# A change to a kernel

A Trainium2 kernel in Tile for eight cores. Each change is traced through the code before it is run; then its result is given, and at the end why.

## The inputs

From the reference program:

~~~python
D_MODEL = 2048
BATCH = 1
SEQ = 512
DEPTH = 1
MEM_LEN = 256
HEAD_DIM = 128
N_CONV_GROUPS = 4
CONV_W = N_CONV_GROUPS * HEAD_DIM
CONV_K = 31
N_FOX_HEADS = 8
FOX_W = N_FOX_HEADS * HEAD_DIM
N_MEM_HEADS = 4
MEM_W = N_MEM_HEADS * HEAD_DIM
MIX_W = CONV_W + FOX_W + MEM_W
Q_BLOCK = 128
EPS = 1e-6
FORGET_BIAS_INIT = 2.0
SPLITS = (
    CONV_W,
    2 * CONV_W,
    3 * CONV_W,
    3 * CONV_W + FOX_W,
    3 * CONV_W + 2 * FOX_W,
    3 * CONV_W + 3 * FOX_W,
    3 * CONV_W + 3 * FOX_W + N_FOX_HEADS,
    3 * CONV_W + 4 * FOX_W + N_FOX_HEADS,
    3 * CONV_W + 4 * FOX_W + N_FOX_HEADS + MEM_W,
)
D_IN = 3 * CONV_W + 4 * FOX_W + N_FOX_HEADS + 2 * MEM_W
kernel_name = "hybrid_conformer_fox_memory_layer"
_drawn_inputs = setup_float32
def setup_float32(seed: int = 0) -> dict:
    key = jax.random.key(0)
    ks = jax.random.split(key, 16)
    n = jax.random.normal
    f32 = jnp.float32
    return {
        "x": n(ks[0], (BATCH, SEQ, D_MODEL), f32),
        "mem": n(ks[1], (BATCH, MEM_LEN, D_MODEL), f32),
        "norm_g": 1.0 + 0.05 * n(ks[2], (DEPTH, D_MODEL), f32),
        "mem_norm_g": 1.0 + 0.05 * n(ks[3], (DEPTH, D_MODEL), f32),
        "w_in": n(ks[4], (DEPTH, D_MODEL, D_IN), f32) * D_MODEL ** -0.5,
        "b_f": FORGET_BIAS_INIT + 0.1 * n(ks[5], (DEPTH, N_FOX_HEADS), f32),
        "conv_w": n(ks[6], (DEPTH, CONV_K, CONV_W), f32) * CONV_K ** -0.5,
        "conv_b": 0.02 * n(ks[7], (DEPTH, CONV_W), f32),
        "conv_ln_g": 1.0 + 0.05 * n(ks[8], (DEPTH, CONV_W), f32),
        "conv_ln_b": 0.02 * n(ks[9], (DEPTH, CONV_W), f32),
        "w_conv_pw": n(ks[10], (DEPTH, CONV_W, CONV_W), f32) * CONV_W ** -0.5,
        "w_mem_kv": n(ks[11], (DEPTH, D_MODEL, 2 * MEM_W), f32) * D_MODEL ** -0.5,
        "w_out": n(ks[12], (DEPTH, MIX_W, D_MODEL), f32) * MIX_W ** -0.5,
        "final_g": 1.0 + 0.05 * n(ks[13], (D_MODEL,), f32),
    }
def setup_float32(seed=0):
    import zlib
    import numpy as np
    out = dict(_drawn_inputs(seed))
    spreads = {}
    factors = {'norm_g': 2.746,
     'mem_norm_g': 8.0,
     'b_f': 52.72,
     'conv_b': 7.977,
     'conv_ln_g': 5.575,
     'conv_ln_b': 36.416}
    for name, (base, spread) in spreads.items():
        noise = np.random.default_rng([zlib.crc32(name.encode()), seed]).standard_normal(out[name].shape)
        drawn = base * np.exp(spread * noise) if base else spread * noise
        out[name] = __import__('jax').numpy.asarray(drawn.astype(out[name].dtype))
    for name, factor in factors.items():
        out[name] = (out[name] * factor).astype(out[name].dtype)
    return out
def setup_inputs():
    return {k: jnp.asarray(v).astype(jnp.bfloat16) for k, v in setup_float32(0).items()}
~~~

## The kernel

This version passes the check below. Lines that stand in the diff are not repeated here, as marked.

~~~python
from concourse import mybir
import concourse.bass as bass
BF = mybir.dt.bfloat16
F32 = mybir.dt.float32
ALU = mybir.AluOpType
ACTF = mybir.ActivationFunctionType
AX = mybir.AxisListType
EPS = 1e-6
AXES = ("core_a", "core_b", "hbm")
GROUPS = [list(range(8))]
S, D = 512, 2048
KT = 16
NEG = -1e30
QSCALE = 128.0 ** -0.5
def input_shard_spec():
    return {
        "mem": (None, AXES, None),
        "conv_w": (None, None, AXES),
        "conv_b": (None, AXES),
        "w_out": (None, None, AXES),
        "final_g": (AXES,),
    }
def kernel(tc, ins, outs):
    nc = tc.nc
    out = outs[0]
# ... lines 26 to 31 stand in the diff
        tc.psum_pool(name="pp", bufs=2) as pp,
# ... lines 33 to 354 stand in the diff
~~~

## The check

Each version is built for the chip and then run in the instruction-level simulator with its race detector on. The run must end, and the outputs must be finite and agree with the reference within bounds. A version can fail by a data race, a semaphore race, a deadlock, NaN or inf, wrong values, a read of memory that it has not written, or a refusal by the build. The simulator fills memory that was never written with NaN and refuses most reads of bytes that still belong to an earlier tile. Tile gives a tile its slot at its first write; tiles of one tag take their slots in the order in which the code first writes them, while other ready work may be reordered; a deadlock over slots is found when the kernel is built. The race detector takes semaphore waits and drains, with what follows from them, as order. Queue order serves between TensorE's matmuls and transposes, except in the row-tile case below; on another engine it does not order a compute instruction's write after an earlier compute instruction's read, whatever the distance. It also counts as data races, when nothing orders them, two engines on one PSUM bank and 32-partition quadrant, reads included; two matmuls from different row tiles of one tiling mode into one bank and quadrant; and two Pool instructions in which different Q7 cores both read or both write the same 16 partitions, the cores being counted from each operand's start partition. A wait on an engine's compute instruction covers its earlier compute instructions. Most reads of SBUF or PSUM bytes last written under another tensor's name are refused, padding included.

## Change 1, to the kernel above

~~~diff
--- before.py
+++ after.py
@@ -26,6 +26,7 @@
     x, mem, w_in = ins["x"], ins["mem"], ins["w_in"]
     V, A, P, T, SP = nc.vector, nc.scalar, nc.gpsimd, nc.tensor, nc.sync
     pid = nc.partition_id()
+    SYNC = mybir.DependencyInfo(mybir.DependencyClass.Sync, mybir.DependencyReason.DATA)
     with (
         tc.sbuf_pool(name="sb", bufs=1) as sb,
         tc.sbuf_pool(name="wk", bufs=2) as wk,
@@ -33,322 +34,415 @@
         tc.psum_pool(name="pm", bufs=4) as pm,
         tc.psum_pool(name="pz", bufs=1) as pz,
     ):
-        xT = [sb.tile([128, 8, 8, 64], BF, name=f"xT{i}", tag=f"xT{i}") for i in range(2)]
-        memT = [sb.tile([128, 8, 8, 32], BF, name=f"memT{i}", tag=f"memT{i}") for i in range(2)]
-        u_all = sb.tile([128, 4, 64], BF, name="u_all")
-        cg_all = sb.tile([128, 4, 64], BF, name="cg_all")
-        yf_all = sb.tile([128, 8, 512], BF, name="yf_all")
-        yc_all = sb.tile([128, 4, 8, 64], BF, name="yc_all")
-        ym_all = sb.tile([128, 4, 512], BF, name="ym_all")
-        z_all = [sb.tile([128, 8, 258], BF, name=f"z_all{b}", tag=f"z_all{b}") for b in range(4)]
-        shared = [xT[0], xT[1], memT[0], memT[1], u_all, cg_all, yf_all, yc_all, ym_all] + z_all
-        xm = sb.tile([96, D], BF, name="xm")
-        SP.dma_start(out=xm[0:64, :], in_=x[0, bass.ds(pid * 64, 64), :])
-        A.dma_start(out=xm[64:96, :], in_=mem[0, :, :])
-        gg = sb.tile([32, 128], BF, name="gg")
-        A.dma_start(out=gg[0:16, :], in_=ins["norm_g"][0, :].rearrange("(j p) -> j p", p=128))
-        A.dma_start(out=gg[16:32, :], in_=ins["mem_norm_g"][0, :].rearrange("(j p) -> j p", p=128))
-        def wslice(eng, dst, col, n, w=w_in):
-            eng.dma_start(out=dst, in_=w[0, :, bass.ds(col, n)].rearrange("(j p) c -> p j c", p=128))
-        w_ab = sb.tile([128, KT, 128], BF, name="w_ab")
-        w_q = sb.tile([128, KT, 128], BF, name="w_q")
-        w_k = sb.tile([128, KT, 128], BF, name="w_k")
-        w_v = sb.tile([128, KT, 130], BF, name="w_v")
-        w_fg = sb.tile([128, KT, 128], BF, name="w_fg")
-        w_mq = sb.tile([128, KT, 128], BF, name="w_mq")
-        w_gt = sb.tile([128, KT, 128], BF, name="w_gt")
-        w_mk = sb.tile([128, KT, 128], BF, name="w_mk")
-        w_mv = sb.tile([128, KT, 64], BF, name="w_mv")
-        hm = pid // 2
-        wslice(SP, w_ab[:, :, 0:64], pid * 64, 64)
-        wslice(SP, w_ab[:, :, 64:128], pid * 64 + 512, 64)
-        cw = sb.tile([16, 128], BF, name="cw")
-        V.memset(cw[:], 0.0)
-        cwf = ins["conv_w"][:].flatten()
-        P.dma_start(out=cw[0:15, :], in_=cwf[0:1920].rearrange("(j c) -> j c", c=128))
-        P.dma_start(out=cw[15:16, 0:64], in_=cwf[1920:1984].rearrange("(j c) -> j c", c=64))
-        wslice(SP, w_q[:], pid * 128 + 1536, 128)
-        wslice(SP, w_k[:], pid * 128 + 2560, 128)
-        wslice(SP, w_v[:, :, 0:128], pid * 128 + 3584, 128)
-        wslice(P, w_v[:, :, 128:129], pid + 4608, 1)
-        wslice(SP, w_mk[:], hm * 128, 128, ins["w_mem_kv"])
-        wslice(SP, w_mv[:], pid * 64 + 512, 64, ins["w_mem_kv"])
-        wslice(SP, w_fg[:], pid * 128 + 4616, 128)
-        wslice(SP, w_mq[:], hm * 128 + 5640, 128)
-        wslice(SP, w_gt[:, :, 0:64], pid * 64 + 6152, 64)
-        wslice(SP, w_gt[:, :, 64:128], pid * 64 + 1024, 64)
-        bf_t = sb.tile([128, 1], BF, name="bf_t")
-        P.dma_start(out=bf_t[:], in_=ins["b_f"][0:1, bass.ds(pid, 1)].to_broadcast([128, 1]))
-        cb_t = sb.tile([64, 1], BF, name="cb_t")
-        P.dma_start(out=cb_t[:], in_=ins["conv_b"][0, :].rearrange("(c o) -> c o", o=1))
-        lng = sb.tile([128, 8], BF, name="lng")
-        P.dma_start(out=lng[:, 0:4], in_=ins["conv_ln_g"][0, :].rearrange("(p c) -> p c", c=4))
-        P.dma_start(out=lng[:, 4:8], in_=ins["conv_ln_b"][0, :].rearrange("(p c) -> p c", c=4))
-        w_pw = sb.tile([128, 4, 512], BF, name="w_pw")
-        SP.dma_start(out=w_pw[:], in_=ins["w_conv_pw"][0, :, :].rearrange("(p c) o -> p c o", c=4))
-        w_o = sb.tile([128, 16, 256], BF, name="w_o")
-        wo = ins["w_out"]
-        SP.dma_start(out=w_o[:, 0:8, :], in_=wo[0, 512:1536, :].rearrange("(r p) c -> p r c", p=128))
-        SP.dma_start(out=w_o[:, 8:12, :], in_=wo[0, 0:512, :].rearrange("(p r) c -> p r c", r=4))
-        SP.dma_start(out=w_o[:, 12:16, :], in_=wo[0, 1536:2048, :].rearrange("(p r) c -> p r c", r=4))
-        x_res = sb.tile([128, 4, 256], BF, name="x_res")
-        SP.dma_start(out=x_res[:], in_=x[0, :, bass.ds(pid * 256, 256)].rearrange("(b p) c -> p b c", p=128))
-        gf = sb.tile([128, 256], BF, name="gf")
-        SP.dma_start(out=gf[:], in_=ins["final_g"][:].rearrange("(o c) -> o c", o=1).to_broadcast([128, 256]))
-        ident = sb.tile([128, 128], BF, name="ident")
+        def st(shape, dt, name):
+            return sb.tile(shape, dt, name=name, tag=name)
+        def pmt(shape, dt, name):
+            return pm.tile(shape, dt, name=name, tag="pm")
+        xT = [st([128, 8, 8, 64], BF, f"xT{i}") for i in range(2)]
+        r_all = st([128, 8, 64], F32, "r_all")
+        memT = [st([128, 8, 8, 32], BF, f"memT{i}") for i in range(2)]
+        u_all = st([128, 4, 64], BF, "u_all")
+        cg_all = st([128, 4, 64], BF, "cg_all")
+        yf_all = st([128, 8, 512], BF, "yf_all")
+        yc_all = st([128, 4, 8, 64], BF, "yc_all")
+        ym_all = [st([128, 4, 256], BF, f"ym_all{i}") for i in range(2)]
+        z_all = [st([128, 8, 258], BF, f"z_all{b}") for b in range(4)]
+        shared = [*xT, r_all, *memT, u_all, cg_all, yf_all, yc_all, *ym_all, *z_all]
+        ident = st([128, 128], BF, "ident")
         P.memset(ident[:], 0.0)
         P.affine_select(out=ident[:], in_=ident[:], pattern=[[-1, 128]], compare_op=ALU.not_equal,
                         fill=1.0, base=0, channel_multiplier=1)
-        id32 = sb.tile([128, 128], F32, name="id32")
+        id32 = st([128, 128], F32, "id32")
         V.tensor_copy(id32[:], ident[:])
-        cmask = sb.tile([128, 128], BF, name="cmask")
-        P.memset(cmask[:], 0.0)
-        P.affine_select(out=cmask[:], in_=cmask[:], pattern=[[-1, 128]], compare_op=ALU.is_ge,
-                        fill=NEG, base=0, channel_multiplier=1)
-        e2 = sb.tile([128, 64], BF, name="e2")
-        V.tensor_copy(e2[0:64, :], ident[0:64, 0:64])
-        V.tensor_copy(e2[64:128, :], ident[64:128, 64:128])
-        mhalf = sb.tile([128, 1], F32, name="mhalf")
+        ones64 = st([64, 128], F32, "ones64")
+        V.memset(ones64[:], 1.0)
+        mhalf = st([64, 1], F32, "mhalf")
         V.memset(mhalf[:], -0.5)
-        ones_m = sb.tile([128, 128], BF, name="ones_m")
-        V.memset(ones_m[:], 1.0)
-        ones32 = sb.tile([1, 512], F32, name="ones32")
-        V.memset(ones32[:], 1.0)
-        U2 = sb.tile([128, 544], BF, name="U2")
-        P.memset(U2[:], 0.0)
-        sq = sb.tile([96, D], BF, name="sq")
-        ss2 = sb.tile([96, 2], F32, name="ss2")
-        A.activation(sq[:, 0:1152], xm[:, 0:1152], ACTF.Square, accum_out=ss2[:, 0:1])
-        V.tensor_tensor_reduce(out=sq[:, 1152:D], in0=xm[:, 1152:D], in1=xm[:, 1152:D], scale=1.0, scalar=0.0,
-                               op0=ALU.mult, op1=ALU.add, accum_out=ss2[:, 1:2])
-        rs = sb.tile([96, 1], F32, name="rs")
-        V.tensor_tensor(out=rs[:], in0=ss2[:, 0:1], in1=ss2[:, 1:2], op=ALU.add)
-        V.tensor_scalar(rs[:], rs[:], D * EPS, None, ALU.add)
-        P.tensor_tensor(out=rs[:], in0=rs[:], in1=mhalf[0:96, :], op=ALU.pow)
-        xs = sb.tile([96, D], BF, name="xs")
-        for hf in range(2):
-            c = slice(hf * 1024, hf * 1024 + 1024)
-            V.tensor_scalar(xs[:, c], xm[:, c], rs[:, 0:1], float(D) ** 0.5, ALU.mult, ALU.mult)
-        ps_g = pm.tile([128, 48], BF, name="ps_g", tag="pm")
-        T.transpose(ps_g[:, 0:32], gg[:], ident[0:32, 0:32])
-        T.transpose(ps_g[:, 32:48], cw[:], ident[0:16, 0:16])
-        gT = sb.tile([128, 48], F32, name="gT")
-        V.tensor_copy(gT[:], ps_g[:])
-        taps = sb.tile([128, 16, 64], BF, name="taps")
-        P.tensor_tensor(out=taps[:], in0=e2[:].unsqueeze(1).to_broadcast([128, 16, 64]),
-                        in1=gT[:, 32:48].unsqueeze(2).to_broadcast([128, 16, 64]), op=ALU.mult)
-        xg = [sb.tile([128, 8, 64], BF, name=f"xg{i}", tag=f"xg{i}") for i in range(2)]
-        mg = [sb.tile([128, 8, 32], BF, name=f"mg{i}", tag=f"mg{i}") for i in range(2)]
-        for hf in range(2):
-            ps_t = pm.tile([128, 8, 96], BF, name="ps_t", tag="pm")
-            for jj in range(8):
-                j = hf * 8 + jj
-                T.transpose(ps_t[:, jj, :], xs[:, j * 128:(j + 1) * 128], ident[0:96, 0:96])
-            V.tensor_tensor(out=xg[hf][:], in0=ps_t[:, :, 0:64],
-                            in1=gT[:, hf * 8:hf * 8 + 8].unsqueeze(2).to_broadcast([128, 8, 64]), op=ALU.mult)
-            V.tensor_tensor(out=mg[hf][:], in0=ps_t[:, :, 64:96],
-                            in1=gT[:, 16 + hf * 8:24 + hf * 8].unsqueeze(2).to_broadcast([128, 8, 32]), op=ALU.mult)
-        with tc.collective(replica_groups=GROUPS, shared_outs=[t[:] for t in shared], sems=13) as cc:
+        xr = st([64, D], BF, "xr")
+        SP.dma_start(out=xr[:], in_=x[0, bass.ds(pid * 64, 64), :])
+        gg = st([32, 128], BF, "gg")
+        A.dma_start(out=gg[0:16, :], in_=ins["norm_g"][0, :].rearrange("(j p) -> j p", p=128))
+        A.dma_start(out=gg[16:32, :], in_=ins["mem_norm_g"][0, :].rearrange("(j p) -> j p", p=128))
+        mr = st([32, D], BF, "mr")
+        A.dma_start(out=mr[:], in_=mem[0, :, :])
+        late = []
+        def wslice(dst, col, n, w=w_in, hold=True):
+            i = SP.dma_start(out=dst, in_=w[0, :, bass.ds(col, n)].rearrange("(j p) c -> p j c", p=128))
+            if hold:
+                late.append(i)
+        def load(dst, src):
+            late.append(SP.dma_start(out=dst, in_=src))
+        w_ab = st([128, KT, 128], BF, "w_ab")
+        w_q = st([128, KT, 128], BF, "w_q")
+        w_k = st([128, KT, 128], BF, "w_k")
+        w_v = st([128, KT, 130], BF, "w_v")
+        w_fg = st([128, KT, 128], BF, "w_fg")
+        w_mq = st([128, KT, 128], BF, "w_mq")
+        w_gt = st([128, KT, 128], BF, "w_gt")
+        w_mk = st([128, KT, 128], BF, "w_mk")
+        w_mv = st([128, KT, 64], BF, "w_mv")
+        cw = st([16, 128], BF, "cw")
+        V.memset(cw[:], 0.0)
+        w_pw = st([128, 4, 512], BF, "w_pw")
+        w_o = st([128, 16, 256], BF, "w_o")
+        x_res = st([128, 4, 256], BF, "x_res")
+        gf = st([128, 256], BF, "gf")
+        bf_t = st([128, 1], BF, "bf_t")
+        cb_t = st([64, 1], BF, "cb_t")
+        lng = st([128, 8], BF, "lng")
+        hm = pid // 2
+        wo = ins["w_out"]
+        cwf = ins["conv_w"][:].flatten()
+        wslice(w_ab[:, :, 0:64], pid * 64, 64, hold=False)
+        wslice(w_ab[:, :, 64:128], pid * 64 + 512, 64, hold=False)
+        wslice(w_q[:], pid * 128 + 1536, 128)
+        load(cw[0:15, :], cwf[0:1920].rearrange("(j c) -> j c", c=128))
+        load(cw[15:16, 0:64], cwf[1920:1984].rearrange("(j c) -> j c", c=64))
+        wslice(w_k[:], pid * 128 + 2560, 128)
+        load(cb_t[:], ins["conv_b"][0, :].rearrange("(c o) -> c o", o=1))
+        wslice(w_v[:, :, 128:129], pid + 4608, 1)
+        wslice(w_v[:, :, 0:128], pid * 128 + 3584, 128)
+        load(bf_t[:], ins["b_f"][0:1, bass.ds(pid, 1)].to_broadcast([128, 1]))
+        wslice(w_fg[:], pid * 128 + 4616, 128)
+        wslice(w_gt[:, :, 0:64], pid * 64 + 6152, 64)
+        wslice(w_gt[:, :, 64:128], pid * 64 + 1024, 64)
+        load(lng[:, 0:4], ins["conv_ln_g"][0, :].rearrange("(p c) -> p c", c=4))
+        load(lng[:, 4:8], ins["conv_ln_b"][0, :].rearrange("(p c) -> p c", c=4))
+        load(w_pw[:], ins["w_conv_pw"][0, :, :].rearrange("(p c) o -> p c o", c=4))
+        wslice(w_mk[:], hm * 128, 128, ins["w_mem_kv"])
+        wslice(w_mv[:], pid * 64 + 512, 64, ins["w_mem_kv"])
+        wslice(w_mq[:], hm * 128 + 5640, 128)
+        load(w_o[:, 0:8, :], wo[0, 512:1536, :].rearrange("(r p) c -> p r c", p=128))
+        load(w_o[:, 8:12, :], wo[0, 0:512, :].rearrange("(p r) c -> p r c", r=4))
+        load(w_o[:, 12:16, :], wo[0, 1536:2048, :].rearrange("(p r) c -> p r c", r=4))
+        load(x_res[:], x[0, :, bass.ds(pid * 256, 256)].rearrange("(b p) c -> p b c", p=128))
+        load(gf[:], ins["final_g"][:].rearrange("(o c) -> o c", o=1).to_broadcast([128, 256]))
+        with (
+            tc.collective(replica_groups=GROUPS, shared_outs=[t[:] for t in shared], sems=len(shared)) as cc,
+            tc.manual_schedule(engines={mybir.EngineType.PE}),
+        ):
             sems = list(cc.sems)
             def bcast(dst, src, **kw):
                 sem = sems.pop(0)
                 inc = cc.remote_dma_broadcast_einops(dst, src, remote_sem=sem, **kw)
                 cc.wait_inc(sem, inc, acquire=[dst])
-            bcast(xT[0][:], xg[0][:], repeat="R p j f -> S p j R f")
-            bcast(xT[1][:], xg[1][:], repeat="R p j f -> S p j R f")
-            bcast(memT[0][:], mg[0][:], repeat="R p j f -> S p j R f")
-            bcast(memT[1][:], mg[1][:], repeat="R p j f -> S p j R f")
+            ps_g = pmt([128, 32], BF, "ps_g")
+            T.transpose(ps_g[:], gg[:], ident[0:32, 0:32])
+            gT = st([128, 32], F32, "gT")
+            V.tensor_copy(gT[:], ps_g[:])
+            ps_t = [pmt([128, 8, 64], BF, f"ps_t{i}") for i in range(2)]
+            xg = [st([128, 8, 64], BF, f"xg{i}") for i in range(2)]
+            for hf in range(2):
+                for jj in range(8):
+                    j = hf * 8 + jj
+                    T.transpose(ps_t[hf][:, jj, :], xr[:, j * 128:(j + 1) * 128], ident[0:64, 0:64])
+                ev = V.tensor_tensor(out=xg[hf][:], in0=ps_t[hf][:],
+                                     in1=gT[:, hf * 8:hf * 8 + 8].unsqueeze(2).to_broadcast([128, 8, 64]), op=ALU.mult)
+                bcast(xT[hf][:], xg[hf][:], repeat="R p j f -> S p j R f")
+            for i in late:
+                tc.add_manual_dep(i.ins, ev.ins.name, SYNC, reason="x goes first")
+            def rstd(src, n, nm):
+                sqj = st([n, D], BF, "sq" + nm)
+                ss = st([n, 1], F32, "ss" + nm)
+                A.activation(sqj[:], src[:], ACTF.Square, accum_out=ss[:])
+                V.tensor_scalar(ss[:], ss[:], 1.0 / D, EPS, ALU.mult, ALU.add)
+                r = st([n, 1], F32, "r" + nm)
+                P.tensor_tensor(out=r[:], in0=ss[:], in1=mhalf[0:n, :], op=ALU.pow)
+                return r
+            rx = rstd(xr, 64, "x")
+            dg = st([64, 64], F32, "dg")
+            V.tensor_scalar(dg[:], id32[0:64, 0:64], rx[:, 0:1], None, ALU.mult)
+            ps_r = pmt([128, 64], F32, "ps_r")
+            T.matmul(ps_r[:], lhsT=ones64[:], rhs=dg[:], start=True, stop=True)
+            rl_ = st([128, 64], F32, "rl_")
+            V.tensor_copy(rl_[:], ps_r[:])
+            bcast(r_all[:], rl_[:], repeat="R p f -> S p R f")
+            R = r_all[:].rearrange("p r f -> p (r f)")
+            cmask = st([128, 128], BF, "cmask")
+            P.memset(cmask[:], 0.0)
+            P.affine_select(out=cmask[:], in_=cmask[:], pattern=[[-1, 128]], compare_op=ALU.is_ge,
+                            fill=NEG, base=0, channel_multiplier=1)
+            e2 = st([128, 64], BF, "e2")
+            V.tensor_copy(e2[0:64, :], ident[0:64, 0:64])
+            V.tensor_copy(e2[64:128, :], ident[64:128, 64:128])
+            ones_m = st([128, 128], BF, "ones_m")
+            V.memset(ones_m[:], 1.0)
+            ones32 = st([1, 512], F32, "ones32")
+            V.memset(ones32[:], 1.0)
+            U2 = st([128, 544], BF, "U2")
+            V.memset(U2[:], 0.0)
             def xk(j):
                 return xT[j // 8][:, j % 8, :, :]
-            def proj(w):
-                ps = pp.tile([128, 8, 64], F32, name="ps_proj", tag="pp")
-                for j in range(KT):
+            def proj(w, name, lo=0, hi=KT, ps=None):
+                if ps is None:
+                    ps = pp.tile([128, 8, 64], F32, name=name, tag="pp")
+                for j in range(lo, hi):
                     T.matmul(ps[:], lhsT=w[:, j, :], rhs=xk(j), start=(j == 0), stop=(j == KT - 1))
+                return ps
+            def flat(ps):
                 return ps[:].rearrange("p r f -> p (r f)")
-            ps = proj(w_ab)
-            th = sb.tile([64, 512], F32, name="th")
-            A.activation(th[:], ps[64:128, :], ACTF.Tanh, scale=0.5)
-            V.scalar_tensor_tensor(out=U2[0:64, 30:542], in0=th[:], scalar=1.0, in1=ps[0:64, :], op0=ALU.add, op1=ALU.mult)
+            def gate(ps, name, dt):
+                g = st([128, 512], F32, "g" + name)
+                V.tensor_tensor(out=g[:], in0=flat(ps), in1=R, op=ALU.mult)
+                t = st([128, 512], F32, "t" + name)
+                A.activation(t[:], g[:], ACTF.Tanh, scale=0.5)
+                s_ = st([128, 512], dt, "s" + name)
+                V.scalar_tensor_tensor(out=s_[:], in0=t[:], scalar=1.0, in1=g[:], op0=ALU.add, op1=ALU.mult)
+                return s_
+            ps = proj(w_ab, "ps_ab")
+            ab = st([128, 512], F32, "ab")
+            V.tensor_tensor(out=ab[:], in0=flat(ps), in1=R, op=ALU.mult)
+            th = st([64, 512], F32, "th")
+            A.activation(th[:], ab[64:128, :], ACTF.Tanh, scale=0.5)
+            V.scalar_tensor_tensor(out=U2[0:64, 30:542], in0=th[:], scalar=1.0, in1=ab[0:64, :], op0=ALU.add, op1=ALU.mult)
             V.tensor_copy(U2[64:128, 29:541], U2[0:64, 30:542])
-            ps = proj(w_q)
-            qT = sb.tile([128, 512], BF, name="qT")
-            A.activation(qT[:], ps, ACTF.Copy, scale=QSCALE)
-            ps = proj(w_k)
-            kT = sb.tile([128, 512], BF, name="kT")
-            V.tensor_copy(kT[:], ps)
-            ps_c = pm.tile([128, 256], F32, name="ps_c", tag="pm")
+            ps_rc = pmt([128, 4], F32, "ps_rc")
+            for b in range(4):
+                T.transpose(ps_rc[:, b:b + 1], r_all[0:1, 2 * b:2 * b + 2, :].rearrange("p r f -> p (r f)"), id32[0:1, 0:1])
+            rcol = st([128, 4], F32, "rcol")
+            V.tensor_copy(rcol[:], ps_rc[:])
+            rm = rstd(mr, 32, "m")
+            ms = st([32, D], F32, "ms")
+            A.activation(ms[:], mr[:], ACTF.Copy, scale=rm[:, 0:1])
+            ps = proj(w_q, "ps_q")
+            qT = st([128, 512], BF, "qT")
+            V.scalar_tensor_tensor(out=qT[:], in0=flat(ps), scalar=QSCALE, in1=R, op0=ALU.mult, op1=ALU.mult)
+            ps_mt = pmt([128, 16, 32], F32, "ps_mt")
+            for j in range(KT):
+                T.transpose(ps_mt[:, j, :], ms[:, j * 128:(j + 1) * 128], id32[0:32, 0:32])
+            mg = [st([128, 8, 32], BF, f"mg{i}") for i in range(2)]
+            for hf in range(2):
+                V.tensor_tensor(out=mg[hf][:], in0=ps_mt[:, hf * 8:hf * 8 + 8, :],
+                                in1=gT[:, 16 + hf * 8:24 + hf * 8].unsqueeze(2).to_broadcast([128, 8, 32]), op=ALU.mult)
+                bcast(memT[hf][:], mg[hf][:], repeat="R p j f -> S p j R f")
+            ps_cw = pmt([128, 16], BF, "ps_cw")
+            T.transpose(ps_cw[:], cw[:], ident[0:16, 0:16])
+            cwT = st([128, 16], F32, "cwT")
+            V.tensor_copy(cwT[:], ps_cw[:])
+            taps = st([128, 16, 64], BF, "taps")
+            V.tensor_tensor(out=taps[:], in0=e2[:].unsqueeze(1).to_broadcast([128, 16, 64]),
+                            in1=cwT[:].unsqueeze(2).to_broadcast([128, 16, 64]), op=ALU.mult)
+            ps = proj(w_k, "ps_k")
+            kT = st([128, 512], BF, "kT")
+            V.tensor_tensor(out=kT[:], in0=flat(ps), in1=R, op=ALU.mult)
+            ps_c = pmt([128, 256], F32, "ps_c")
             for jj in range(16):
                 for h in range(2):
                     T.matmul(ps_c[h * 64:(h + 1) * 64, :], lhsT=taps[:, jj, :], rhs=U2[:, 2 * jj + h * 256:2 * jj + h * 256 + 256],
                              start=(jj == 0), stop=(jj == 15))
-            cb32 = sb.tile([64, 1], F32, name="cb32")
+            cb32 = st([64, 1], F32, "cb32")
             V.tensor_copy(cb32[:], cb_t[:])
-            u_c = sb.tile([64, 512], BF, name="u_c")
+            u_c = st([64, 512], BF, "u_c")
             for h in range(2):
                 V.tensor_scalar(u_c[:, h * 256:(h + 1) * 256], ps_c[h * 64:(h + 1) * 64, :], 0.5, cb32[:, 0:1], ALU.mult, ALU.add)
             bcast(u_all[:], u_c[:], rearrange="R (a b) (S f) -> S (R a) b f", sizes={"a": 16, "b": 4, "f": 64})
-            v_sb = sb.tile([128, 4, 128], BF, name="v_sb")
-            fz = sb.tile([128, 4], F32, name="fz")
+            v_sb = st([128, 4, 128], BF, "v_sb")
+            fz = st([128, 4], F32, "fz")
+            bf32 = st([128, 1], F32, "bf32")
+            V.tensor_copy(bf32[:], bf_t[:])
             for hb in range(2):
-                ps_v = pm.tile([128, 2, 129], F32, name="ps_v", tag="pm")
+                ps_v = pz.tile([128, 2, 129], F32, name=f"ps_v{hb}", tag=f"pz{hb}")
                 for bb in range(2):
                     b = hb * 2 + bb
                     for j in range(KT):
-                        T.matmul(ps_v[:, bb, :], lhsT=xT[j // 8][:, j % 8, 2 * b:2 * b + 2, :].rearrange("p r f -> p (r f)"), rhs=w_v[:, j, 0:129],
-                                 start=(j == 0), stop=(j == KT - 1))
-                A.activation(v_sb[:, 2 * hb:2 * hb + 2, :], ps_v[:, :, 0:128], ACTF.Copy)
-                V.tensor_scalar(fz[:, 2 * hb:2 * hb + 2], ps_v[:, :, 128], 1.0, None, ALU.mult)
-            bf32 = sb.tile([128, 1], F32, name="bf32")
-            V.tensor_copy(bf32[:], bf_t[:])
+                        T.matmul(ps_v[:, bb, :], lhsT=xT[j // 8][:, j % 8, 2 * b:2 * b + 2, :].rearrange("p r f -> p (r f)"),
+                                 rhs=w_v[:, j, 0:129], start=(j == 0), stop=(j == KT - 1))
+                V.tensor_tensor(out=fz[:, 2 * hb:2 * hb + 2], in0=ps_v[:, :, 128], in1=rcol[:, 2 * hb:2 * hb + 2], op=ALU.mult)
+                for bb in range(2):
+                    b = hb * 2 + bb
+                    A.activation(v_sb[:, b, :], ps_v[:, bb, 0:128], ACTF.Copy, scale=rcol[:, b:b + 1])
             V.tensor_scalar(fz[:], fz[:], bf32[:, 0:1], None, ALU.add)
-            nz = sb.tile([128, 4], F32, name="nz")
-            V.tensor_scalar(nz[:], fz[:], -1.0, None, ALU.mult)
-            na = sb.tile([128, 4], F32, name="na")
-            V.tensor_tensor(out=na[:], in0=nz[:], in1=fz[:], op=ALU.min)
-            ee = sb.tile([128, 4], F32, name="ee")
+            na = st([128, 4], F32, "na")
+            V.scalar_tensor_tensor(out=na[:], in0=fz[:], scalar=-1.0, in1=fz[:], op0=ALU.mult, op1=ALU.min)
+            ee = st([128, 4], F32, "ee")
             A.activation(ee[:], na[:], ACTF.Exp)
-            ln = sb.tile([128, 4], F32, name="ln")
+            ln = st([128, 4], F32, "ln")
             A.activation(ln[:], ee[:], ACTF.Ln, bias=1.0)
-            lf = sb.tile([128, 4], F32, name="lf")
+            lf = st([128, 4], F32, "lf")
             V.scalar_tensor_tensor(out=lf[:], in0=fz[:], scalar=0.0, in1=ln[:], op0=ALU.min, op1=ALU.subtract)
-            ps_f = pm.tile([1, 512], F32, name="ps_f", tag="pm")
-            for b in range(4):
-                T.transpose(ps_f[:, b * 128:(b + 1) * 128], lf[:, b:b + 1], id32[:])
-            crow = sb.tile([1, 512], F32, name="crow")
-            V.tensor_tensor_scan(out=crow[:], data0=ones32[:], data1=ps_f[:], initial=0.0, op0=ALU.mult, op1=ALU.add)
-            ps_b = pm.tile([128, 512], F32, name="ps_b", tag="pm")
-            T.matmul(ps_b[:], lhsT=ones32[:, 0:128], rhs=crow[:], start=True, stop=True)
-            cbc = sb.tile([128, 512], F32, name="cbc")
-            A.activation(cbc[:], ps_b[:], ACTF.Copy)
-            PT = sb.tile([128, 4, 512], BF, name="PT")
-            nm = sb.tile([128, 4], F32, name="nm")
-            rl = sb.tile([128, 4], F32, name="rl")
-            for qb in range(4):
-                n = (qb + 1) * 128
-                ps_s = pm.tile([128, 512], F32, name="ps_s", tag="pm")
-                T.matmul(ps_s[:, 0:n], lhsT=qT[:, qb * 128:n], rhs=kT[:, 0:n], start=True, stop=False)
-                T.matmul(ps_s[:, qb * 128:n], lhsT=ident[:], rhs=cmask[:], start=False, stop=True)
-                s_sb = wk.tile([128, 512], F32, name="s_sb", tag="s_sb")
-                V.tensor_tensor(out=s_sb[:, 0:n], in0=ps_s[:, 0:n], in1=cbc[:, 0:n], op=ALU.subtract)
-                V.reduce_max(nm[:, qb:qb + 1], s_sb[:, 0:n], axis=AX.X, negate=True)
-                pe = wk.tile([128, 512], BF, name="pe", tag="pe")
-                A.activation(pe[:, 0:n], s_sb[:, 0:n], ACTF.Exp, bias=nm[:, qb:qb + 1], accum_out=rl[:, qb:qb + 1])
-                V.reciprocal(rl[:, qb:qb + 1], rl[:, qb:qb + 1])
-                V.tensor_scalar(pe[:, 0:n], pe[:, 0:n], rl[:, qb:qb + 1], 0.5, ALU.mult, ALU.mult)
-                ps_p = pm.tile([128, 4, 128], BF, name="ps_p", tag="pm")
-                for kb in range(qb + 1):
-                    T.transpose(ps_p[:, kb, :], pe[:, kb * 128:(kb + 1) * 128], ident[:])
-                V.tensor_copy(PT[:, 0:qb + 1, qb * 128:n], ps_p[:, 0:qb + 1, :])
-            ps_o = pm.tile([128, 512], F32, name="ps_o", tag="pm")
-            for qb in range(4):
-                for kb in range(qb + 1):
-                    T.matmul(ps_o[:, qb * 128:(qb + 1) * 128], lhsT=v_sb[:, kb, :], rhs=PT[:, kb, qb * 128:(qb + 1) * 128],
-                             start=(kb == 0), stop=(kb == qb))
-            ps = proj(w_fg)
-            tg = sb.tile([128, 512], F32, name="tg")
-            A.activation(tg[:], ps, ACTF.Tanh, scale=0.5)
-            sg = sb.tile([128, 512], F32, name="sg")
-            V.scalar_tensor_tensor(out=sg[:], in0=tg[:], scalar=1.0, in1=ps, op0=ALU.add, op1=ALU.mult)
-            y_f = sb.tile([128, 512], BF, name="y_f")
-            V.tensor_tensor(out=y_f[:], in0=sg[:], in1=ps_o[:], op=ALU.mult)
-            bcast(yf_all[:], y_f[:], repeat="R p f -> S p R f")
-            ps = proj(w_gt)
-            tg2 = sb.tile([128, 512], F32, name="tg2")
-            A.activation(tg2[:], ps, ACTF.Tanh, scale=0.5)
-            sg2 = sb.tile([128, 512], BF, name="sg2")
-            V.scalar_tensor_tensor(out=sg2[:], in0=tg2[:], scalar=1.0, in1=ps, op0=ALU.add, op1=ALU.mult)
-            bcast(cg_all[:], sg2[64:128, :], rearrange="R (a b) (S f) -> S (R a) b f", sizes={"a": 16, "b": 4, "f": 64})
-            ps_m = pm.tile([128, 128], F32, name="ps_m", tag="pm")
+            ps = proj(w_fg, "ps_fg", 0, 8)
+            ps_m = pmt([128, 128], F32, "ps_m")
             for c in range(4):
                 T.matmul(ps_m[:, 0:64], lhsT=ones_m[:], rhs=u_all[:, c, :], start=(c == 0), stop=(c == 3))
-            ud = sb.tile([128, 4, 64], F32, name="ud")
-            mu = sb.tile([128, 64], F32, name="mu")
+            ud = st([128, 4, 64], F32, "ud")
+            mu = st([128, 64], F32, "mu")
             V.tensor_scalar(mu[:], ps_m[:, 0:64], -1.0 / 512, None, ALU.mult)
             V.tensor_tensor(out=ud[:], in0=u_all[:], in1=mu[:].unsqueeze(1).to_broadcast([128, 4, 64]), op=ALU.add)
-            usq = sb.tile([128, 4, 64], BF, name="usq")
+            usq = st([128, 4, 64], BF, "usq")
             V.tensor_tensor(out=usq[:], in0=ud[:], in1=ud[:], op=ALU.mult)
+            proj(w_fg, "ps_fg", 8, KT, ps)
             for c in range(4):
                 T.matmul(ps_m[:, 64:128], lhsT=ones_m[:], rhs=usq[:, c, :], start=(c == 0), stop=(c == 3))
-            rv = sb.tile([128, 64], F32, name="rv")
+            sg = gate(ps, "fg", F32)
+            rv = st([128, 64], F32, "rv")
             V.tensor_scalar(rv[:], ps_m[:, 64:128], 1.0 / 512, EPS, ALU.mult, ALU.add)
             A.activation(rv[:], rv[:], ACTF.Ln)
             A.activation(rv[:], rv[:], ACTF.Exp, scale=-0.5)
             V.tensor_tensor(out=ud[:], in0=ud[:], in1=rv[:].unsqueeze(1).to_broadcast([128, 4, 64]), op=ALU.mult)
-            ln32 = sb.tile([128, 8], F32, name="ln32")
+            ln32 = st([128, 8], F32, "ln32")
             V.tensor_copy(ln32[:], lng[:])
             V.tensor_tensor(out=ud[:], in0=ud[:], in1=ln32[:, 0:4].unsqueeze(2).to_broadcast([128, 4, 64]), op=ALU.mult)
             V.tensor_tensor(out=ud[:], in0=ud[:], in1=ln32[:, 4:8].unsqueeze(2).to_broadcast([128, 4, 64]), op=ALU.add)
-            ut = sb.tile([128, 4, 64], F32, name="ut")
+            ut = st([128, 4, 64], F32, "ut")
             A.activation(ut[:], ud[:], ACTF.Tanh, scale=0.5)
-            us = sb.tile([128, 4, 64], BF, name="us")
+            us = st([128, 4, 64], BF, "us")
             V.scalar_tensor_tensor(out=us[:], in0=ut[:], scalar=1.0, in1=ud[:], op0=ALU.add, op1=ALU.mult)
-            ps_w = pm.tile([128, 4, 64], F32, name="ps_w", tag="pm")
+            ps_f = pmt([1, 512], F32, "ps_f")
+            for b in range(4):
+                T.transpose(ps_f[:, b * 128:(b + 1) * 128], lf[:, b:b + 1], id32[:])
+            crow = st([1, 512], F32, "crow")
+            V.tensor_tensor_scan(out=crow[:], data0=ones32[:], data1=ps_f[:], initial=0.0, op0=ALU.mult, op1=ALU.add)
+            PT = st([128, 4, 512], BF, "PT")
+            nm = st([128, 4], F32, "nm")
+            rl = st([128, 4], F32, "rl")
+            cbc = st([128, 512], F32, "cbc")
+            pes = [None] * 4
+            def scores(qb):
+                n = (qb + 1) * 128
+                ps_s = pmt([128, 512], F32, f"ps_s{qb}")
+                T.matmul(ps_s[:, 0:n], lhsT=qT[:, qb * 128:n], rhs=kT[:, 0:n], start=True, stop=False)
+                T.matmul(ps_s[:, qb * 128:n], lhsT=ident[:], rhs=cmask[:], start=False, stop=True)
+                s_sb = wk.tile([128, 512], F32, name="s_sb", tag="s_sb")
+                V.tensor_tensor_reduce(out=s_sb[:, 0:n], in0=ps_s[:, 0:n], in1=cbc[:, 0:n], scale=1.0, scalar=-3.0e38,
+                                       op0=ALU.subtract, op1=ALU.max, accum_out=nm[:, qb:qb + 1])
+                V.tensor_scalar(nm[:, qb:qb + 1], nm[:, qb:qb + 1], -1.0, None, ALU.mult)
+                pe = wk.tile([128, 512], BF, name="pe", tag="pe", bufs=4)
+                A.activation(pe[:, 0:n], s_sb[:, 0:n], ACTF.Exp, bias=nm[:, qb:qb + 1], accum_out=rl[:, qb:qb + 1])
+                V.reciprocal(rl[:, qb:qb + 1], rl[:, qb:qb + 1])
+                V.tensor_scalar(pe[:, 0:n], pe[:, 0:n], rl[:, qb:qb + 1], 0.5, ALU.mult, ALU.mult)
+                pes[qb] = pe
+            def probsT(qb):
+                n = (qb + 1) * 128
+                ps_p = pmt([128, 4, 128], BF, f"ps_p{qb}")
+                for kb in range(qb + 1):
+                    T.transpose(ps_p[:, kb, :], pes[qb][:, kb * 128:(kb + 1) * 128], ident[:])
+                V.tensor_copy(PT[:, 0:qb + 1, qb * 128:n], ps_p[:, 0:qb + 1, :])
+            ps = proj(w_gt, "ps_gt", 0, 6)
+            ps_b = pmt([128, 512], F32, "ps_b")
+            T.matmul(ps_b[:], lhsT=ones64[0:1, :], rhs=crow[:], start=True, stop=True)
+            A.activation(cbc[:], ps_b[:], ACTF.Copy)
+            proj(w_gt, "ps_gt", 6, KT, ps)
+            sg2 = gate(ps, "gt", BF)
+            bcast(cg_all[:], sg2[64:128, :], rearrange="R (a b) (S f) -> S (R a) b f", sizes={"a": 16, "b": 4, "f": 64})
+            scores(0)
+            scores(1)
+            ps_w = pmt([128, 4, 64], F32, "ps_w")
             for co in range(4):
                 for ci in range(4):
                     T.matmul(ps_w[:, co, :], lhsT=w_pw[:, ci, co::4], rhs=us[:, ci, :], start=(ci == 0), stop=(ci == 3))
-            y_c = sb.tile([128, 4, 64], BF, name="y_c")
+            y_c = st([128, 4, 64], BF, "y_c")
             V.scalar_tensor_tensor(out=y_c[:], in0=ps_w[:], scalar=0.25, in1=cg_all[:], op0=ALU.mult, op1=ALU.mult)
             bcast(yc_all[:], y_c[:], repeat="R p c f -> S p c R f")
             ps = pp.tile([128, 8, 32], F32, name="ps_mk", tag="pp")
             for j in range(KT):
                 T.matmul(ps[:], lhsT=w_mk[:, j, :], rhs=memT[j // 8][:, j % 8, :, :], start=(j == 0), stop=(j == KT - 1))
-            mkT = sb.tile([128, 256], BF, name="mkT")
-            V.tensor_copy(mkT[:], ps[:].rearrange("p r f -> p (r f)"))
+            mkT = st([128, 256], BF, "mkT")
+            V.tensor_copy(mkT[:], flat(ps))
+            probsT(0)
+            scores(2)
             ps = pp.tile([128, 2, 64], F32, name="ps_mv", tag="pp")
             for mb in range(2):
                 for j in range(KT):
-                    T.matmul(ps[:, mb, :], lhsT=memT[j // 8][:, j % 8, 4 * mb:4 * mb + 4, :].rearrange("p r f -> p (r f)"), rhs=w_mv[:, j, :], start=(j == 0), stop=(j == KT - 1))
-            mv = sb.tile([128, 2, 64], BF, name="mv")
+                    T.matmul(ps[:, mb, :], lhsT=memT[j // 8][:, j % 8, 4 * mb:4 * mb + 4, :].rearrange("p r f -> p (r f)"),
+                             rhs=w_mv[:, j, :], start=(j == 0), stop=(j == KT - 1))
+            mv = st([128, 2, 64], BF, "mv")
             V.tensor_copy(mv[:], ps[:])
-            ps = proj(w_mq)
-            mqT = sb.tile([128, 512], BF, name="mqT")
-            A.activation(mqT[:], ps, ACTF.Copy, scale=QSCALE)
-            PTm = sb.tile([128, 2, 512], BF, name="PTm")
-            nm2 = sb.tile([128, 4], F32, name="nm2")
-            rl2 = sb.tile([128, 4], F32, name="rl2")
-            for hb in range(2):
-                ps_s = pm.tile([128, 2, 256], F32, name="ps_s2", tag="pm")
+            probsT(1)
+            scores(3)
+            ps = proj(w_mq, "ps_mq", 0, 8)
+            probsT(2)
+            proj(w_mq, "ps_mq", 8, KT, ps)
+            mqT = st([128, 512], BF, "mqT")
+            V.scalar_tensor_tensor(out=mqT[:], in0=flat(ps), scalar=QSCALE, in1=R, op0=ALU.mult, op1=ALU.mult)
+            probsT(3)
+            ps_o = pmt([128, 512], F32, "ps_o")
+            for qb in range(4):
+                for kb in range(qb + 1):
+                    T.matmul(ps_o[:, qb * 128:(qb + 1) * 128], lhsT=v_sb[:, kb, :], rhs=PT[:, kb, qb * 128:(qb + 1) * 128],
+                             start=(kb == 0), stop=(kb == qb))
+            y_f = st([128, 512], BF, "y_f")
+            V.tensor_tensor(out=y_f[:], in0=sg[:], in1=ps_o[:], op=ALU.mult)
+            bcast(yf_all[:], y_f[:], repeat="R p f -> S p R f")
+            nm2 = st([128, 4], F32, "nm2")
+            rl2 = st([128, 4], F32, "rl2")
+            PTm = [st([128, 2, 256], BF, f"PTm{i}") for i in range(2)]
+            y_m = [st([64, 256], BF, f"y_m{i}") for i in range(2)]
+            ps_z = [pz.tile([128, 2, 256], F32, name=f"ps_z{i}", tag=f"pz{i}") for i in range(2)]
+            pe2 = [None] * 4
+            def mscores(hb):
+                ps_s = pmt([128, 2, 256], F32, f"ps_ms{hb}")
                 for bb in range(2):
                     qb = 2 * hb + bb
                     T.matmul(ps_s[:, bb, :], lhsT=mqT[:, qb * 128:(qb + 1) * 128], rhs=mkT[:], start=True, stop=True)
                 V.reduce_max(nm2[:, 2 * hb:2 * hb + 2], ps_s[:], axis=AX.X, negate=True)
-                ps_p = pm.tile([128, 2, 2, 128], BF, name="ps_p2", tag="pm")
                 for bb in range(2):
                     qb = 2 * hb + bb
-                    pe = wk.tile([128, 256], BF, name="pe2", tag="pe2")
+                    pe = wk.tile([128, 256], BF, name="pe2", tag="pe2", bufs=4)
                     A.activation(pe[:], ps_s[:, bb, :], ACTF.Exp, bias=nm2[:, qb:qb + 1], accum_out=rl2[:, qb:qb + 1])
                     V.reciprocal(rl2[:, qb:qb + 1], rl2[:, qb:qb + 1])
                     V.tensor_scalar(pe[:], pe[:], rl2[:, qb:qb + 1], 0.5, ALU.mult, ALU.mult)
+                    pe2[qb] = pe
+            def mprobs(hb):
+                ps_p = pmt([128, 2, 2, 128], BF, f"ps_mp{hb}")
+                for bb in range(2):
                     for mb in range(2):
-                        T.transpose(ps_p[:, mb, bb, :], pe[:, mb * 128:(mb + 1) * 128], ident[:])
-                V.tensor_copy(PTm[:, :, hb * 256:(hb + 1) * 256], ps_p[:].rearrange("p m b q -> p m (b q)"))
-            ps_om = pm.tile([64, 512], F32, name="ps_om", tag="pm")
-            for mb in range(2):
-                T.matmul(ps_om[:], lhsT=mv[:, mb, :], rhs=PTm[:, mb, :], start=(mb == 0), stop=(mb == 1))
-            y_m = sb.tile([64, 512], BF, name="y_m")
-            V.tensor_tensor(out=y_m[:], in0=sg2[0:64, :], in1=ps_om[:], op=ALU.mult)
-            bcast(ym_all[:], y_m[:], repeat="R (a b) f -> S (R a) b f", sizes={"a": 16, "b": 4})
-            ps_z = [pz.tile([128, 2, 256], F32, name=f"ps_z{i}", tag=f"pz{i}") for i in range(2)]
-            for b in range(4):
-                pzb = ps_z[b // 2][:, b % 2, :]
+                        T.transpose(ps_p[:, mb, bb, :], pe2[2 * hb + bb][:, mb * 128:(mb + 1) * 128], ident[:])
+                V.tensor_copy(PTm[hb][:], ps_p[:].rearrange("p m b q -> p m (b q)"))
+            def mout(hb):
+                ps_om = pmt([64, 256], F32, f"ps_om{hb}")
+                for mb in range(2):
+                    T.matmul(ps_om[:], lhsT=mv[:, mb, :], rhs=PTm[hb][:, mb, :], start=(mb == 0), stop=(mb == 1))
+                V.tensor_tensor(out=y_m[hb][:], in0=sg2[0:64, hb * 256:(hb + 1) * 256], in1=ps_om[:], op=ALU.mult)
+                bcast(ym_all[hb][:], y_m[hb][:], repeat="R (a b) f -> S (R a) b f", sizes={"a": 16, "b": 4})
+            def zfox(b):
                 for r in range(8):
-                    T.matmul(pzb, lhsT=yf_all[:, r, b * 128:(b + 1) * 128], rhs=w_o[:, r, :], start=(r == 0), stop=False)
+                    T.matmul(ps_z[b // 2][:, b % 2, :], lhsT=yf_all[:, r, b * 128:(b + 1) * 128], rhs=w_o[:, r, :],
+                             start=False, stop=False)
+            def zconv(b):
                 for c in range(4):
-                    T.matmul(pzb, lhsT=yc_all[:, c, 2 * b:2 * b + 2, :].rearrange("p r f -> p (r f)"), rhs=w_o[:, 8 + c, :], start=False, stop=False)
+                    T.matmul(ps_z[b // 2][:, b % 2, :], lhsT=yc_all[:, c, 2 * b:2 * b + 2, :].rearrange("p r f -> p (r f)"),
+                             rhs=w_o[:, 8 + c, :], start=(c == 0), stop=False)
+            def zmem(b):
                 for c in range(4):
-                    T.matmul(pzb, lhsT=ym_all[:, c, b * 128:(b + 1) * 128], rhs=w_o[:, 12 + c, :], start=False, stop=(c == 3))
+                    T.matmul(ps_z[b // 2][:, b % 2, :], lhsT=ym_all[b // 2][:, c, (b % 2) * 128:(b % 2) * 128 + 128],
+                             rhs=w_o[:, 12 + c, :], start=False, stop=(c == 3))
+            def zout(b):
                 zf = wk.tile([128, 256], F32, name="zf", tag="zf")
-                V.tensor_tensor(out=zf[:], in0=pzb, in1=x_res[:, b, :], op=ALU.add)
+                V.tensor_tensor(out=zf[:], in0=ps_z[b // 2][:, b % 2, :], in1=x_res[:, b, :], op=ALU.add)
                 zs = wk.tile([128, 258], BF, name="zs", tag="zs", bufs=4)
                 zj = wk.tile([128, 256], F32, name="zj", tag="zj")
                 A.activation(zj[:], zf[:], ACTF.Square, accum_out=zs[:, 256:258].bitcast(F32))
                 V.tensor_tensor(out=zs[:, 0:256], in0=zf[:], in1=gf[:], op=ALU.mult)
                 bcast(z_all[b][:].bitcast(mybir.dt.int32), zs[:].bitcast(mybir.dt.int32), repeat="R p f -> S p R f")
+            mscores(0)
+            zconv(0)
+            zconv(1)
+            mscores(1)
+            zconv(2)
+            zconv(3)
+            mprobs(0)
+            mout(0)
+            mprobs(1)
+            mout(1)
+            zfox(0)
+            zfox(1)
+            zmem(0)
+            zout(0)
+            zmem(1)
+            zout(1)
+            zfox(2)
+            zmem(2)
+            zout(2)
+            zfox(3)
+            zmem(3)
+            zout(3)
+            mh2 = st([128, 1], F32, "mh2")
+            V.memset(mh2[:], -0.5)
             for b in range(4):
-                st = wk.tile([128, 1], F32, name="st", tag="st")
-                V.reduce_sum(st[:], z_all[b][:, :, 256:258].bitcast(F32).rearrange("p r o -> p (r o)"), axis=AX.X)
-                V.tensor_scalar(st[:], st[:], D * EPS, None, ALU.add)
-                P.tensor_tensor(out=st[:], in0=st[:], in1=mhalf[:], op=ALU.pow)
+                s1 = wk.tile([128, 1], F32, name="s1", tag="s1")
+                V.reduce_sum(s1[:], z_all[b][:, :, 256:258].bitcast(F32).rearrange("p r o -> p (r o)"), axis=AX.X)
+                V.tensor_scalar(s1[:], s1[:], 1.0 / D, EPS, ALU.mult, ALU.add)
+                P.tensor_tensor(out=s1[:], in0=s1[:], in1=mh2[:], op=ALU.pow)
                 ob = wk.tile([128, 8, 256], BF, name="ob", tag="ob", bufs=4)
-                V.tensor_scalar(ob[:], z_all[b][:, :, 0:256], st[:, 0:1], float(D) ** 0.5, ALU.mult, ALU.mult)
+                V.tensor_scalar(ob[:], z_all[b][:, :, 0:256], s1[:, 0:1], None, ALU.mult)
                 SP.dma_start(out=out[0, b * 128:(b + 1) * 128, :], in_=ob[:].rearrange("p r c -> p (r c)"))
~~~

### Trace

1. The diff, hunk by hunk.
 - `SYNC` is added, a dependency descriptor.
 - Tiles go through `st` and `pmt`. `r_all` is new, `ym_all` splits in two, and `sems=len(shared)`.
 - The loads on the Pool queue move to the SP queue, and most loads are collected in `late`, tied by `add_manual_dep` to `ev`.
 - x is broadcast unnormalised. The row scale `r` goes out as `r_all` and is applied after the projections (`R`, `rcol`).
 - mem is normalised in `ms`, F32, and transposed into `ps_mt`.
 - `ps_v` moves to tags `pz0`/`pz1`, which `ps_z` reuses.
 - `scores`, `probsT`, `mscores`, `mprobs` and `mout` are interleaved with projections. PE runs under `manual_schedule`.
 - The output product is split into `zconv`, `zfox`, `zmem`, `zout` with new `start` flags. The `st` statistic becomes `s1`.

2. Semaphores. `shared` holds xT 2, r_all 1, memT 2, u_all, cg_all, yf_all, yc_all (4), ym_all 2, z_all 4, which is 15. The calls of `bcast` are xT 2, r 1, mem 2, u 1, cg 1, yc 1, yf 1, ym 2, z 4, also 15. `sems.pop(0)` never runs dry and each broadcast has its own semaphore.

3. Does `late` form a cycle? `ev` at hf=1 reads `ps_t[1]` and `gT`. These come from `xr` (first SP load), `gg` (Activation queue) and `ident`; none is in `late`. The two `w_ab` loads are unheld and precede the held ones. With the held loads following `ev`, no path returns to them. The builder's treatment of an edge whose target is traced later is not printed; nothing visible opposes it.

4. PSUM space. Tag `pp` has 2 banks, `pm` 4, `pz0` and `pz1` one each: 8 in all. `ps_mt` is 16*32*4 = 2048 bytes, exactly one bank; `ps_v` is 2*129*4 = 1032; `ps_z` is 2*256*4 = 2048, one bank for two row blocks. It fits.

5. Does tag `pm` deadlock with PE order fixed? The first-write order is g, t0, t1, r, rc, mt, cw, c, m, f, b, s0, s1, w, p0, s2, p1, s3, p2, p3, o, ms0, ms1, mp0, om0, mp1, om1. For each tile it is enough that those four or more places earlier are released.
 - First: four places before `ps_rc` is `ps_g`, freed by the copy to `gT`.
 - Middle: four places before `ps_s1` is `ps_m`, whose last read is the `rv` operation, fed by PE work already issued. Four places before `ps_s3` is `ps_w`, read by `y_c`, which needs `cg_all`, sent before `scores(0)`.
 - Last: four places before `ps_om0` is `ps_o`, read by `y_f`, and four before `ps_om1` is `ps_ms1`, read by the Exp of `mscores(1)`.
 
 All releases depend on earlier PE work, so no cycle appears. `pe` and `pe2` have four buffers each: `pe2` for four live tiles, `pe` for at most two.

6. Tag `pz`. `ps_z` objects are created early but take the slot at the first `zconv` write. `ps_v0` and `ps_v1` are last read by the `fz` product and the `v_sb` copies, all earlier than those matmuls. Within `ps_v`, bb=0 finishes all 16 matmuls before bb=1 starts, and nothing accumulates into bb=0 afterwards, so the second start does no harm.

7. Are the moved scales right? `dg` is diag(r), so `ones64` times it gives r along the free axis in every partition: `ps_r[p, f] = r_f`. `r_all` flattened is 512 tokens. `rcol[:, b]` transposes a [1, 128] row of it into tokens on partitions, matching `ps_v` rows. Both `v_sb` and `fz` use it, `fz` before the bias. `R` multiplies ab, q, k, fg, gt and mq. The power carries `1.0 / D` and EPS, so no sqrt(D) factor is missing.

8. Operands. `th` at partition 0 and `ab[0:64]` both start in quadrant 0. Pool instructions touch only SBUF (`ss`, `mhalf`, `mh2`, masks). `tensor_tensor_reduce` has one PSUM input, `ps_s`, and one SBUF input. `cbc` is written by the Activation copy before `scores(0)`. `cw` is memset before its loads. The column of `w_v` beyond 129 is never read.

9. `ps_m` holds two groups in one bank: columns 0:64 and then 64:128. The first group finishes before the second's start clears bits, and its data stay readable. Is that safe? Yes: no later matmul adds into 0:64, and Tile serialises engines on a bank. Likewise `ps_ms` groups are single matmuls.

10. The output accumulation. `zconv` writes `ps_z[b // 2][:, b % 2, :]` with `start=(c == 0)`; `zfox` uses `start=False, stop=False`; `zmem` uses `start=False, stop=(c == 3)`. The PE order is `zconv(0)`, `zconv(1)`, `mscores(1)`, `zconv(2)`, `zconv(3)`, then `zfox(0)`, `zfox(1)`, `zmem(0)`, and so on. Do two open groups in one bank disturb each other?
 - `zconv(0)`: c=0 starts, clears the bits of the bank of `ps_z[0]`, writes columns 0:256 and sets their bits. c=1..3 accumulate. The sum of four conv products stands in 0:256.
 - `zconv(1)`: c=0 starts on columns 256:512 of the same bank, all 128 partitions. The Trainium skill (PSUM) states that a starting matmul clears the bits, not the data, of the whole 2 KiB bank on the quadrants written. The bits of 0:256 are now clear while group 0 is unfinished.
 - `zfox(0)`: r=0 has `start=False` on 0:256, finds clear bits and overwrites. The conv sum for block 0 is lost. r=1..7 then accumulate, and `zmem(0)` adds four more.
 - `zfox(1)`: the bits of 256:512 were set by `zconv(1)` and nothing cleared them, so block 1 is right.
 - Blocks 2 and 3 repeat this in `ps_z[1]`: `zconv(3)` clears block 2's bits, and `zfox(2)` overwrites block 2's conv sum.

11. Could order save it? PE is under `manual_schedule`, so the code's order holds, and matmuls complete in program order. No read or copy takes the conv sum out before `zfox(0)`. The removed loop ran each block's 16 matmuls to the end before the next block's start, so the hazard is new.

12. Is the loss visible? Tokens 0–127 and 256–383 lose the whole conv branch. `conv_ln_g` is scaled by 5.575 and `conv_ln_b` by 36.416, so the branch's activations are well above rounding size, and its product with a quarter of the output matrix's rows adds a substantial part to z. The lost sum also alters the final norm's statistic. Everything remains finite: the overwriting values are written data, so neither NaN nor an unwritten read follows.

13. Weighing. Semaphores, slots, scales and operands close on the printed lines. The certain fault on every schedule is `start=(c == 0)` in `zconv` for the second block of each bank, before `zfox` resumes the first with `start=False`. No race or deadlock is seen ahead of it. The forecast is a run that ends with finite but wrong outputs in two of the four row blocks.

Verdict before the run: it gives wrong values (chance of passing: 6 in 100).

### Result

The version was refused by the build.

~~~text
ValueError: Not enough space for pool "wk" with 32.1875 kb per partition, max_allocated=0 in MemoryType.SB. There was 27.59375 kb per partition left
Pool allocated at kernel.py:38
~~~

## Trying a fix

The message says that pool `wk` needs 32.1875 kb per partition and 27.59375 kb were left, so 4704 bytes are missing. The tags of `wk` sum to 4096 `s_sb`, 4096 `pe`, 2048 `pe2`, 2048 `zf`, 2176 `zs`, 2048 `zj`, 64 `s1` and 16384 `ob`: 32960 bytes, the figure named. Change 1 raised `pe` and `pe2` to four buffers, and `st` gives every tile of `sb` its own slot, `sqx`, `sqm`, `tfg` and `tgt` included. A repair must free 4704 bytes. `sqj` is never read, and `tfg` is dead after `sfg`, so one slot for each pair frees 4096 + 2048 = 6144, keeping all buffering. Step 10's fault also stands: `zconv` may start only the first block of each bank, whose start clears the second block's bits too.

~~~diff
--- before.py
+++ after.py
@@ -143,5 +143,5 @@
                 tc.add_manual_dep(i.ins, ev.ins.name, SYNC, reason="x goes first")
             def rstd(src, n, nm):
-                sqj = st([n, D], BF, "sq" + nm)
+                sqj = sb.tile([n, D], BF, name="sq" + nm, tag="sqj")
                 ss = st([n, 1], F32, "ss" + nm)
                 A.activation(sqj[:], src[:], ACTF.Square, accum_out=ss[:])
@@ -185,5 +185,5 @@
                 g = st([128, 512], F32, "g" + name)
                 V.tensor_tensor(out=g[:], in0=flat(ps), in1=R, op=ALU.mult)
-                t = st([128, 512], F32, "t" + name)
+                t = sb.tile([128, 512], F32, name="t" + name, tag="tgate")
                 A.activation(t[:], g[:], ACTF.Tanh, scale=0.5)
                 s_ = st([128, 512], dt, "s" + name)
@@ -402,5 +402,5 @@
                 for c in range(4):
                     T.matmul(ps_z[b // 2][:, b % 2, :], lhsT=yc_all[:, c, 2 * b:2 * b + 2, :].rearrange("p r f -> p (r f)"),
-                             rhs=w_o[:, 8 + c, :], start=(c == 0), stop=False)
+                             rhs=w_o[:, 8 + c, :], start=(b % 2 == 0 and c == 0), stop=False)
             def zmem(b):
                 for c in range(4):
~~~

With 6144 bytes freed, 34400 stand against the 32960 that `wk` needs, a margin of 1440. The shared slots add waits only on earlier work, so no cycle follows. Block 1 or 3 now finds clear bits and overwrites on its first matmul, then accumulates, while the sum of block 0 or 2 keeps its bits. The remaining risk is a fault that the refusal hid, above all the `late` edges to a later instruction, or an objection to the unstarted group. Chance of passing: 72 in 100.

The patched version stopped with an error in the simulator.

~~~text
concourse.bass_interp.WorkerFailure: Worker process crashed during simulation: 2 (exit code 1), 3 (exit code 1), 4 (exit code 1), 5 (exit code 1), 6 (exit code 1), 7 (exit code 1), 8 (exit code 1)
Worker 2 raised RuntimeError: I-843: start=False matmul into ps_z0_749 outside an open accumulation group in that PSUM bank (none started, already stopped, or the data belongs to another group): missing start=True?
(The other workers' errors are in this exception's `raised`, and on stderr.)
~~~

### A second try, on top of the first

The build now fits, so the space fault is gone; the first try's cure for step 10 fell short. The message names `ps_z0` and a `start=False` matmul outside an open group in its bank. It does not say which call. Most likely it is `zmem(1)` with c=0. `zmem(0)` stops the only group of the bank before `zmem(1)` adds. One repair gives each block its own start and stop, with no second group of its bank open between them. So `start=(c == 0)` returns, `zconv(0)` and `zconv(2)` stay early in two banks, and `zconv(1)` and `zconv(3)` move behind the stops in `zmem(0)` and `zmem(2)`.

~~~diff
--- before.py
+++ after.py
@@ -402,5 +402,5 @@
                 for c in range(4):
                     T.matmul(ps_z[b // 2][:, b % 2, :], lhsT=yc_all[:, c, 2 * b:2 * b + 2, :].rearrange("p r f -> p (r f)"),
-                             rhs=w_o[:, 8 + c, :], start=(b % 2 == 0 and c == 0), stop=False)
+                             rhs=w_o[:, 8 + c, :], start=(c == 0), stop=False)
             def zmem(b):
                 for c in range(4):
@@ -417,8 +417,6 @@
             mscores(0)
             zconv(0)
-            zconv(1)
             mscores(1)
             zconv(2)
-            zconv(3)
             mprobs(0)
             mout(0)
@@ -426,7 +424,8 @@
             mout(1)
             zfox(0)
-            zfox(1)
             zmem(0)
             zout(0)
+            zconv(1)
+            zfox(1)
             zmem(1)
             zout(1)
@@ -434,4 +433,5 @@
             zmem(2)
             zout(2)
+            zconv(3)
             zfox(3)
             zmem(3)
~~~

Every block of a bank now runs its 16 matmuls from start to stop before the other block starts, as in the passing kernel, and the early groups of blocks 0 and 2 lie in different banks. `zout(0)` reads finished columns, and Tile orders that read against `zconv(1)`. No slot or semaphore count changes. What may remain is a race or a value outside the bounds that shows only once the simulation runs to its end. Chance of passing: 82 in 100.

The patched version passed the check.

The pass confirms both cures together: shared `sqj` and `tgate` slots fit, and sequential groups keep each block's sum. Neither hunk was tested alone, nor the patched version on a chip. It gives up the early `zconv(1)` and `zconv(3)`. A bank per block, as with the `pp` banks after `ps_mq`, would meet the same condition and could keep them early. Which call the message meant stays unconfirmed: what the simulator refused is one start per bank together with the unchanged stops in `zmem`.

## Why change 1 failed

The deciding rule, that a pool must fit in what the pools before it leave, comes from the message. Before the change `sb` held one `sq` tile and no F32 `ms`, and `pe` and `pe2` had two buffers.

The second fault's rule is on the Trainium skill's PSUM page: a starting matmul clears a whole bank's bits on the quadrants it writes. The simulator further wants each unstarted matmul of this kernel inside an open group; the old loop closed each block's group first.

On a chip. The build refuses this version, so no program exists and nothing reaches a chip.

The trace in hindsight. No step summed SBUF space. Step 4 ends "It fits" after adding only PSUM banks, and step 13 declares that slots close; SBUF space was assumed. The diff pointed there: it adds `r_all`, an F32 `ms` of 8192 bytes, `ab`, a `g` tile in each gate, a second `sq` tile and four-deep `pe` and `pe2`, all with printed shapes. Summed in padded bytes, the tiles of `sb` take 184576, 180.25 KiB. With 32.1875 for `wk` that gives 212.4375, above the roughly 208 usable on the Trainium skill's SBUF page, before any run.

Steps 10 to 12, the lost conv sum for blocks 0 and 2, follow from the PSUM page, but no run shows the wrong values: the build stopped change 1 first, and the first try had already altered the start flags. The simulator then refused an unstarted matmul outside an open group. By the PSUM page, trn2 would overwrite where the bits are clear and add after a stop, so that refusal alone does not show wrong values on a chip. The patched version has neither trouble, since each block's group ends before the other group of its bank starts. The ranking in step 13 was wrong, and so was its forecast of a run that ends: a build refusal comes before any value. The slot order in step 5 recounts correctly.

To carry over. When a change gives many tiles their own tags, adds F32 copies or deepens buffers, sum every SBUF pool in padded bytes against the roughly 208 KiB per partition before tracing values; a PSUM bank count says nothing about SBUF. Where two accumulation groups share a bank and a quadrant, finish one before the other starts, or give each its own bank. The PSUM page also allows a single start for groups on disjoint columns, but the simulator refused that in the form of the first try.
